# A change to a kernel

A Trainium2 kernel in raw Bass. Each change is traced through the code before it is run; then its result is given, and at the end why.

## The inputs

From the reference program:

~~~python
D_MODEL = 1024
BATCH = 1
SEQ = 256
DEPTH = 4
N_MIXERS = 3
N_MLA_LAYERS = (DEPTH + 2) // 3
N_SWA_LAYERS = (DEPTH + 1) // 3
N_FOX_LAYERS = DEPTH // 3
BLOCK = 128
NEG_INF = -1e30
RMS_EPS = 1e-6
LN_EPS = 1e-5
DEEPNORM_ALPHA = (2 * DEPTH) ** 0.25
DEEPNORM_BETA = (8 * DEPTH) ** -0.25
MLA_HEADS = 16
MLA_NOPE_DIM = 64
MLA_ROPE_DIM = 32
MLA_V_DIM = 64
MLA_Q_RANK = 384
MLA_KV_RANK = 256
ROPE_THETA = 10000.0
MLA_WIDTH = MLA_HEADS * MLA_V_DIM
MLA_IN = MLA_Q_RANK + MLA_KV_RANK + MLA_ROPE_DIM + MLA_WIDTH
SWA_Q_HEADS = 16
SWA_KV_HEADS = 4
SWA_GROUP = SWA_Q_HEADS // SWA_KV_HEADS
SWA_HEAD_DIM = 64
WINDOW = 128
SWA_WIDTH = SWA_Q_HEADS * SWA_HEAD_DIM
SWA_KV_WIDTH = SWA_KV_HEADS * SWA_HEAD_DIM
SWA_IN = 2 * SWA_WIDTH + 2 * SWA_KV_WIDTH
FOX_HEADS = 16
FOX_HEAD_DIM = 64
FOX_WIDTH = FOX_HEADS * FOX_HEAD_DIM
FOX_IN = 4 * FOX_WIDTH + FOX_HEADS
DEPTH_2 = 1
POOL_WINDOWS = (2, 4, 8, 16)
POOL_GROUPS = len(POOL_WINDOWS)
POOL_WIDTH = D_MODEL // 2
EPS = 1e-6
def setup_inputs(seed=0):
    out = dict(first_inputs(seed))
    for name, value in second_inputs(seed + 1).items():
        if name != "x":
            out[name + "_2"] = value
    return out
def setup_inputs(seed=0):
    import zlib
    import numpy as np
    out = dict(_drawn_inputs(seed))
    spreads = {}
    factors = {'mla_q_norm': 8.0,
     'mla_kv_norm': 8.0,
     'swa_sinks': 8.0,
     'b_ada_2': 4.449,
     'norm_mix_g_2': 8.0,
     'pool_scale_2': 3.227,
     'norm_ffn_g_2': 23.878,
     'norm_final_g_2': 7.813}
    for name, (base, spread) in spreads.items():
        noise = np.random.default_rng([zlib.crc32(name.encode()), seed]).standard_normal(out[name].shape)
        drawn = base * np.exp(spread * noise) if base else spread * noise
        out[name] = jnp.asarray(drawn.astype(out[name].dtype))
    for name, factor in factors.items():
        out[name] = (out[name] * factor).astype(out[name].dtype)
    return out
~~~

## The kernel

This version passes the check below. Parts that the changes do not touch are left out, as marked.

~~~python
import concourse.bass as bass
import numpy as np
from concourse import mybir
from contextlib import ExitStack
F32 = mybir.dt.float32
F32R = mybir.dt.float32r
U32 = mybir.dt.uint32
BF16 = mybir.dt.bfloat16
ALU = mybir.AluOpType
ACT = mybir.ActivationFunctionType
AX = mybir.AxisListType
P = 128
S = 256
B = S // P
D = 1024
KD = D // P
DEPTH = 4
ALPHA = float((2 * DEPTH) ** 0.25)
# ... lines 19 to 21 left out
HEADS = 16
HD = 64
Q_RANK, KV_RANK, ROPE = 384, 256, 32
MLA_DK = HD + ROPE
MLA_IN = Q_RANK + KV_RANK + ROPE + D
LATENT = Q_RANK + KV_RANK
MLA_GATE = LATENT + ROPE
# ... lines 29 to 31 left out
MOBA_HEADS = 8
# ... lines 33 to 35 left out
PG = len(POOL_WINDOWS)
# ... lines 37 to 41 left out
COLS = 512
CK = 4
CHUNK = CK * COLS
PIECE = CHUNK // 2
PACE = 15
PK = CK // 2
RAW = 2
RING = 4
# ... lines 50 to 55 stand in the diff
ARENA = NKEYS * S
X_TOK = 22528
REST = X_TOK + B * D
KEPT = [("ident", P), ("iota", NKEYS), ("zeros", P)]
# ... lines 60 to 100 left out
class Unit:
    def __init__(self, plan, kind, dst, how, ktiles=KD, cols=COLS, pieces=0, k0=0, col0=0, tiles=4, width=P, pair=None, at=0,
                 block=None, after=()):
        self.kind, self.dst, self.how = kind, dst, how
        self.ktiles, self.cols, self.pieces, self.k0, self.col0 = ktiles, cols, pieces, k0, col0
        self.tiles, self.width = tiles, width
        self.n = len(plan)
        self.at, self.block = at, block
        projected = [u.pair for u in plan if u.pair < PAIRS]
        self.pair = pair if pair is not None else PAIRS - 1 - projected[-1] if projected else 0
        same = [u for u in plan if u.pair == self.pair]
        self.before = after[0] if after else same[-1] if same else None
        last = plan[-1].count if plan else {"act": 0, "dve": 0}
        self.count = dict(last)
        self.pieces_done = (plan[-1].pieces_done if plan else 0) + pieces
        self.fulls = (plan[-1].fulls if plan else 0) + (pieces == 0)
        self.part_count = []
        for engine, _ in how:
            engines = ("act", "dve") if engine == "both" else (engine,)
            for e in engines:
                self.count[e] += 1
            self.part_count.append({e: self.count[e] for e in engines})
# ... lines 123 to 129 stand in the diff
          pool_w_in, pool_scale_in, aug_in, keys_in, x_spill, mod_rows, out):
    n_chunks = stream.shape[0]
    with ExitStack() as ctx:
        def sb(name, shape, dt=F32):
            return ctx.enter_context(nc.sbuf_tensor(name, shape, dt))
        def sem(name):
            return ctx.enter_context(nc.semaphore(name))
        raw = sb("raw", [P, RAW, CHUNK])
        w_hi = sb("w_hi", [P, RING, PIECE], F32R)
        w_lo = sb("w_lo", [P, RING, PIECE], F32R)
        xT_hi = sb("xT_hi", [P, KD, S], F32R)
        xT_lo = sb("xT_lo", [P, KD, S], F32R)
        arena = sb("arena", [P, ARENA])
# ... lines 143 to 159 left out
        banks = ctx.enter_context(nc.psum_tensor("banks", [P, 8, COLS], F32))
        def const(name):
            names = [n for n, _ in TABLES]
            a = sum(n for _, n in TABLES[:names.index(name)])
            n = dict(TABLES)[name]
            if a < KEPT_W:
                return kept[:, a:a + n]
            return arena[:, REST + a - KEPT_W:REST + a - KEPT_W + n]
        def cut(at, *dims):
            n = int(np.prod(dims))
            v = arena[:, at:at + n]
            if len(dims) == 1:
                return v
            names = "abc"[:len(dims)]
            spec = {names[k]: dims[k] for k in range(1, len(dims))}
            return v.rearrange(f"p ({' '.join(names)}) -> p {' '.join(names)}", **spec)
        def bank_of(unit, part):
            return banks[:, 2 * unit.pair + unit.at + part, :]
        def third_bank(L):
            return 2 * L["late"][1].pair + 1
        def score_bank(h, third):
            if third is None or h < 4:
                return banks[:, 4 + h % 2]
            return banks[:, (4, third, 5)[(h - 4) % 3]]
        ident = const("ident")
# ... lines 185 to 192 stand in the diff
        forget_mask = cut(11264, HEADS, 3, P)
        slope_mask = cut(11264, HEADS, 3 * P)
        forget = cut(10240, 3, S)[0:HEADS]
        ada_sum = [cut(21824, COLS), cut(32256, COLS), cut(26624, COLS)]
        moba = dict(mod=cut(0, 6, D), h=cut(6144, B, D), u=cut(8192, B, AW), q=cut(9216, B, AW), k=cut(10240, B, AW),
                    v=cut(11264, B, AW), gates=cut(12288, B, 2 * D), qT=cut(16384, 4, S), kT=cut(17408, 4, S),
                    o=cut(18432, B, AW), diffT=cut(20480, PG, S), m=cut(6144, B, D), pw=cut(26112, PG, P),
                    tmp=cut(27136, 4, MOBA_HEADS, 8), ps=cut(27392, PG),
# ... lines 201 to 224 left out
        plan = []
        def turn_units(dstT, tiles, width=P, how=COPY2, t_at=0):
            found = []
            for t0 in range(0, tiles, 4):
                n = min(4, tiles - t0)
                cuts = [(t_at + t0, t_at + t0 + min(n, 2))] + ([(t_at + t0 + 2, t_at + t0 + n)] if n > 2 else [])
                dst = [cut if dstT is None else dstT[0:width, cut[0]:cut[1]] for cut in cuts]
                found.append(Unit(plan, "turn", dst, how[:len(dst)], col0=t0, tiles=n, width=width))
            return found
        def split_turn_units(tiles, t_at=0):
            return turn_units(None, tiles, how=SPLIT2, t_at=t_at)
# ... lines 236 to 245 stand in the diff
            first = Unit(plan, "token", [x_tok[:, b, 0:COLS] for b in range(B)], [("dve", how)] * B, pieces=4)
            last = Unit(plan, "token", [x_tok[:, 0, COLS:D]], [("dve", how)], col0=COLS)
            other = Unit(plan, "token", [x_tok[:, 1, COLS:D]], [("dve", how)], col0=COLS, pieces=4, pair=last.pair, at=1,
                         after=(last.before,))
            return [first, last, other]
        def block_turn_units(closing, blocks=range(B), earlier=()):
            found = []
            for b in blocks:
                for half in range(2):
                    after = (earlier[half],) if earlier else (closing[0],) if closing else (None,)
                    found.append(Unit(plan, "turn", [(4 * half, 4 * half + 4, b)], [("both", "split")], col0=4 * half,
                                      pair=closing[0].pair if closing else b, at=half, block=b, after=after))
# ... lines 258 to 261 left out
        layers = []
        for l in range(DEPTH):
            kind = ("mla", "swa", "fox")[l % 3]
            L = dict(kind=kind, l=l)
            if l == 0:
                L["xT"] = block_turn_units(None)
            else:
                L["xT"] = layers[-1]["next"]
# ... lines 270 to 279 stand in the diff
            elif kind == "swa":
                L["gate"] = token_units(attn["gate"], D, SILU2)
                L["kv"] = [Unit(plan, "mixed", [attn["kT"][:, 0:2], attn["v"][:, :, 0:256]], COPY2, pieces=4)]
                L["q"] = feature_units(attn["qT"], KD, [("act", "scaled"), ("dve", "scaled")])
# ... lines 284 to 332 left out
        kept_loaded = sem("kept_loaded")
        x_loaded = [sem(f"x_loaded{b}") for b in range(B)]
        tables_loaded, ln_loaded, norm_loaded = sem("tables_loaded"), sem("ln_loaded"), sem("norm_loaded")
        spilled, keys_loaded, end_loaded = sem("spilled"), sem("keys_loaded"), sem("end_loaded")
        piece_hi, piece_lo, hidden_hi, hidden_lo = sem("piece_hi"), sem("piece_lo"), sem("hidden_hi"), sem("hidden_lo")
        fox_loaded, moba_loaded, g2_loaded = sem("fox_loaded"), sem("moba_loaded"), sem("g2_loaded")
        piece_landed = [sem(f"piece_landed{s}") for s in range(RAW * CK // PK)]
        piece_used, unit_full = sem("piece_used"), sem("unit_full")
        evac_act, evac_dve = sem("evac_act"), sem("evac_dve")
        x_ready, x_half, h_half = sem("x_ready"), sem("x_half"), sem("h_half")
        ln_used = sem("ln_used")
        dve_order, act_order = sem("dve_order"), sem("act_order")
# ... lines 345 to 351 stand in the diff
        out_full, out_taken, gated_heads = sem("out_full"), sem("out_taken"), sem("gated_heads")
        f_abs, f_exp, f_ready = sem("f_abs"), sem("f_exp"), sem("f_ready")
        f_stored, f_spread, f_masked = sem("f_stored"), sem("f_spread"), sem("f_masked")
        c_loaded, mod_stored, mod_loaded = sem("c_loaded"), sem("mod_stored"), sem("mod_loaded")
        bada_loaded, sum_cleared, ada_used = sem("bada_loaded"), sem("sum_cleared"), sem("ada_used")
        ada_summed = sem("ada_summed")
        c_silu, h_ready, merged_ready = sem("c_silu"), sem("h_ready"), sem("merged_ready")
        eps_ready = sem("eps_ready")
        shifted_ready, exp_ready, pick_ready = sem("shifted_ready"), sem("exp_ready"), sem("pick_ready")
        a_taken = sem("a_taken")
        wf_split = sem("wf_split")
        key_matched = sem("key_matched")
        hot_ready, g_full, g_taken = sem("hot_ready"), sem("g_full"), sem("g_taken")
        rms_ready, half_ready, root_ready, gained = sem("rms_ready"), sem("half_ready"), sem("root_ready"), sem("gained")
        stored = sem("stored")
        first_block, end_ready = sem("first_block"), sem("end_ready")
        evac_sem = {"act": evac_act, "dve": evac_dve}
        def wait_full(eng, unit):
            if unit.pieces:
                eng.wait_ge(piece_used, unit.pieces_done)
            else:
                eng.wait_ge(unit_full, unit.fulls)
        def wait_put(eng, units):
            for e in ("act", "dve"):
                counts = [part[e] for u in units for part in u.part_count if e in part]
                if counts:
                    eng.wait_ge(evac_sem[e], max(counts))
        def half_raw(s):
            return raw[:, s // 2, (s % 2) * PIECE:(s % 2 + 1) * PIECE]
        part_of_piece = []
        for unit in plan:
            for n in range(unit.pieces):
                if unit.kind in ("token", "feature", "mixed") and unit.ktiles > PK * n:
                    part_of_piece.append((min(PK, unit.ktiles - PK * n), unit.cols))
                else:
                    part_of_piece.append((PK, COLS))
        def used(view, piece):
            ktiles, cols = part_of_piece[piece]
# ... lines 390 to 395 stand in the diff
        n_pieces = 2 * (n_chunks - DEPTH * ADA_CHUNKS)
        FIRST_U = n_pieces - 2 * NKEYS
        FIRST_V = n_pieces - NKEYS
        HALF = NKEYS // 2
        PICK_EXP, PICK_TURNED = 13, 14
        @block.sync
        def _(sp):
            sp.dma_start(x_tok[:, 0], x_in[0:P, :]).then_inc(x_loaded[0], 16)
            split, summed, at = 0, 0, 0
            freed = []
            for L in layers:
# ... lines 407 to 411 left out
                at = out_chunks[-1] + 1
# ... lines 413 to 429 left out
            for n in (0, 1, 2, 3, 4, 5, 8, 9, 10, 11, 12, 13, 14, 15, 6, 7):
                for half in range(2):
                    sp.wait_ge(*freed[-2 * RAW])
                    s = len(freed) % (2 * RAW)
                    sp.dma_start(half_raw(s), stream[at + n][:, half * PIECE:(half + 1) * PIECE]).then_inc(piece_landed[s], 16)
# ... lines 435 to 437 left out
            with sp.Fori(at // RAW, n_chunks // RAW) as turn:
                for s in range(RAW):
                    for half in range(2):
                        sp.wait_ge(piece_lo, 2 * RAW * turn - 2 * RAW + 2 * s + half + 1 - 2 * DEPTH * ADA_CHUNKS)
                        sp.dma_start(half_raw(2 * s + half), stream[RAW * turn + s][:, half * PIECE:(half + 1) * PIECE]).then_inc(
# ... lines 443 to 449 left out
        def _(pool):
            def load(dst, src, signal):
                pool.dma_start(dst, src).then_inc(signal, 16)
# ... lines 453 to 456 left out
            def gate_heads(l):
# ... lines 458 to 464 left out
                if L["kind"] == "swa":
                    for taken, lo, hi in SWA_GROUPS:
                        pool.wait_ge(out_taken, HEADS * l + taken)
                        for b in range(B):
                            mine, by = (x[:, b, HD * (lo // 8 * 8):HD * (lo // 8 * 8 + 8)].rearrange("p (a n) -> p a n", a=2)[
                                :, :, HD * (lo % 8):HD * (lo % 8 + hi - lo)] for x in (o, gate))
                            ins = pool.tensor_tensor(mine, mine, by, ALU.mult)
                        ins.then_inc(gated_heads, 1)
                else:
                    for lo, hi in GATE_GROUPS:
                        pool.wait_ge(out_taken, HEADS * l + hi)
                        mine = o[:, :, lo * HD:hi * HD]
# ... lines 477 to 487 stand in the diff
                pool.tensor_tensor(tmp[1], x2, sin, ALU.mult)
                pool.tensor_tensor(tmp[2], x2, cos, ALU.mult)
                pool.tensor_tensor(tmp[3], x1, sin, ALU.mult).then_inc(queries_turned, 1)
                pool.wait_ge(queries_turned, turned[0] + 1)
                pool.tensor_tensor(x1, tmp[0], tmp[1], ALU.subtract)
                pool.tensor_tensor(x2, tmp[2], tmp[3], ALU.add).then_inc(queries_turned, 1)
                turned[0] += 2
                pool.wait_ge(queries_turned, turned[0])
# ... lines 496 to 501 left out
            for l in range(DEPTH):
# ... lines 503 to 509 left out
                if layers[l]["kind"] == "swa":
                    wait_full(pool, layers[l - 1]["oT"][1])
                    pool.wait_ge(tables_loaded, 16)
                    for h in range(HEADS):
                        slope = float(2.0 ** (-8.0 * (h + 1) / HEADS))
                        pool.tensor_scalar(slope_mask[:, h], const("dist"), -slope, None, ALU.mult).then_inc(slopes_ready, 1)
                if layers[l]["kind"] == "fox":
                    sums = x_spill[0:2].rearrange("a b n -> (a b n)")
                    pool.wait_ge(f_ready, 1)
                    pool.dma_start(sums.rearrange("(h t) -> h t", t=S), forget[:, 0]).then_inc(f_stored, 16)
                    pool.wait_ge(f_stored, 16)
                    spread = sums.rearrange("(h t) -> h t", t=S).partition_broadcast(P)
                    for part, block in ((1, 0), (2, 1)):
# ... lines 523 to 532 stand in the diff
                    load(moba["mod"][:, 0:3].rearrange("p a n -> p (a n)"), rows(mod_rows[0, 0:3 * D]), mod_loaded)
                    load(gain, rows(g2_in[0]), g2_loaded)
                    load(moba["pw"], pool_w_in, moba_loaded)
                    load(moba["ps"], pool_scale_in, moba_loaded)
                for i in range(ADA_UNITS):
                    n = ADA_UNITS * l + i
                    wait_put(pool, [layers[l]["ada"][i // 2]])
# ... lines 540 to 561 left out
        def _(pe):
            piece = [0]
            def bank_free(unit):
                if unit.before is not None and unit.pair < PAIRS:
                    wait_put(pe, [unit.before])
            def take_piece(ahead=0):
                pe.wait_ge(piece_lo, piece[0] + ahead + 1)
# ... lines 569 to 573 left out
            def parts_product(out, stationary, moving, first, last, **k):
                pe.matmul(out, stationary[0], moving[0], start=first, stop=False, **k)
                pe.matmul(out, stationary[0], moving[1], start=False, stop=False, **k)
                return pe.matmul(out, stationary[1], moving[0], start=False, stop=last, **k)
            def project(unit, late=()):
                bank_free(unit)
                two = [bank_of(unit, 0), bank_of(unit, 1)]
                k = 0
                for _ in range(unit.pieces):
# ... lines 583 to 585 left out
                    for kt in range(min(PK, unit.ktiles - k)):
                        first, last = k == 0, k == unit.ktiles - 1
                        a = unit.k0 + k
                        if unit.kind == "token":
# ... lines 590 to 595 stand in the diff
                                                   [x[:, kt, t * P:(t + 1) * P] for x in w], [xT_hi[:, a], xT_lo[:, a]],
                                                   first and t % 2 == 0, last, skip_group_check=True)
                        else:
                            for t in range(2):
# ... lines 600 to 607 left out
            def block_products(unit, block, bank, w, k, kt):
                first, last = k == 0, k == KD - 1
                x = [part[:, k, block * P:(block + 1) * P] for part in (xT_hi, xT_lo)]
                return parts_product(bank[:, 0:unit.cols], x, [part[:, kt, 0:unit.cols] for part in w], first, last,
                                     skip_group_check=True)
# ... lines 613 to 636 left out
            def turn(unit, src):
                bank_free(unit)
                if unit.block is not None:
                    for t in range(unit.tiles):
                        c = (unit.col0 + t) * P
                        mm = pe.transpose(bank_of(unit, 0)[:, t * P:(t + 1) * P], src[:, unit.block, c:c + P], ident)
                    mm.then_inc(unit_full, 1)
                    return
                for t in range(unit.tiles):
                    for b in range(B):
                        c = (unit.col0 + t) * unit.width
                        mm = pe.transpose(bank_of(unit, t // 2)[0:unit.width, (t % 2) * S + b * P:(t % 2) * S + (b + 1) * P],
                                          src[:, b, c:c + unit.width], ident)
                mm.then_inc(unit_full, 1)
# ... lines 651 to 721 left out
            def attention(heads, q, k, v, ada=(), late=(), beside=(), gated=None, third=None):
                g0 = heads_done[0]
                late_pair[0] = late
                def turn_probs(h):
                    g = g0 + h
                    pe.wait_ge(probs_ready, g + 1)
                    if g >= 2:
                        pe.wait_ge(out_taken, g - 1)
                    for c in range(3):
                        mm = pe.transpose(banks[:, 6 + g % 2, c * P:(c + 1) * P], probs[:, g % 2, c * P:(c + 1) * P], ident)
                    mm.then_inc(probsT_full, 1)
                def outputs(h):
                    g = g0 + h
                    pe.wait_ge(probsT_ready, g + 1)
                    o = banks[:, 6 + g % 2, 3 * P:3 * P + 2 * HD]
                    pt = probsT[:, g % 2]
                    pe.matmul(o[:, 0:HD], pt[:, 0:P], v(h, 0), start=True, stop=True, skip_group_check=True)
                    pe.matmul(o[:, HD:2 * HD], pt[:, P:2 * P], v(h, 0), start=False, stop=False, skip_group_check=True)
                    pe.matmul(o[:, HD:2 * HD], pt[:, 2 * P:3 * P], v(h, 1), start=False, stop=True,
                              skip_group_check=True).then_inc(out_full, 1)
                for i in range(heads + 2):
                    if i == 0 and i in ada:
                        wait_put(pe, late[:1])
                        ada_chunk(0)
                    if beside and i == 2:
                        wait_put(pe, late)
                    if third is not None and i >= 3:
                        if i % 2 and i + 1 < heads:
                            pair_scores(i + 1, q, k, third)
                    elif i != 1 and max(i + 1, 2) < heads:
                        scores(max(i + 1, 2), q, k)
                    if i and i in ada:
                        wait_put(pe, late)
                        ada_chunk(ada.index(i))
                    if 1 <= i <= heads:
                        turn_probs(i - 1)
                    if i == heads + 1 and gated is not None:
                        turn_gated(gated[0], 0, gated[1])
                    if i >= 2:
                        outputs(i - 2)
                    if 0 <= i - 2 < 4 * len(beside):
                        project_half(beside[(i - 2) // 4], (i - 2) % 4)
                heads_done[0] += heads
            def open_layer(unit, turned, ready, count, src, between=None):
                def turn_block(b):
                    for half in range(2):
                        pe.wait_ge(ready, count + 2 * b + half + 1)
# ... lines 769 to 781 left out
            for L in layers:
# ... lines 783 to 787 left out
                    open_first(opening, L["xT"])
                if L["kind"] == "mla":
                    for u in L["w_in"][1:]:
                        project(u)
# ... lines 792 to 817 stand in the diff
                    for u in L["gate"][1:] + L["kv"] + L["q"][:1]:
                        project(u)
                    wait_put(pe, L["kv"] + L["q"][:1])
                    def half(h):
                        return HD * (h // SWA_GROUP % 2)
                    def queries(n):
                        h = SWA_ORDER[n]
                        return attn["qT"][half(h):half(h) + HD, h // 8 * 4 + h % 4]
                    def keys(n):
# ... lines 827 to 836 left out
                else:
# ... lines 838 to 849 left out
                    queries = lambda h: attn["qT"][HD * (h % 2):HD * (h % 2 + 1), h // 2]
                    keys = lambda h: attn["kT"][HD * (h % 2):HD * (h % 2 + 1), h // 2]
# ... lines 852 to 859 left out
                project_closing(L["out"][1:])
            open_layer(M["u"][0], M["hT"], h_half, 0, moba["h"], lambda: ada_rows(DEPTH - 1))
            for u in M["q"] + M["k"] + M["gates"][:2]:
                project(u)
# ... lines 864 to 870 stand in the diff
            bank_free(unit)
            pe.wait_ge(moba_loaded, 48)
            wait_put(pe, M["u"])
            for g in range(PG):
# ... lines 875 to 880 left out
            wait_put(pe, M["qT"] + M["kT"])
            queries = lambda h: moba["qT"][HD * (h % 2):HD * (h % 2 + 1), h // 2]
            keys = lambda h: moba["kT"][HD * (h % 2):HD * (h % 2 + 1), h // 2]
# ... lines 884 to 988 left out
        def _(act):
            order = [0]
            def link(ins):
                order[0] += 1
# ... lines 993 to 1008 stand in the diff
                evacuate_only(unit)
                split_ahead(unit.pieces_done)
            def evacuate_only(unit):
                for part, (engine, how) in enumerate(unit.how):
                    if engine == "dve":
                        continue
                    wait_full(act, unit)
                    dst = unit.dst[part]
# ... lines 1017 to 1026 stand in the diff
                        for t in range(2):
                            ins = act.activation(xT_hi[:, dst[0] + t], bank_of(unit, part)[:, t * S:(t + 1) * S], ACT.Copy,
                                                 scale=moba["ps"][:, dst[0] + t:dst[0] + t + 1])
                        ins.then_inc(evac_act, 1)
                        continue
                    n = int(np.prod(dst.shape[1:]))
                    src = bank_of(unit, part)[0:dst.shape[0], 0:n]
                    if len(dst.shape) == 3:
                        src = src.rearrange("p (a n) -> p a n", a=dst.shape[1])
                    if how == "scaled":
                        act.activation(dst, src, ACT.Copy, scale=HD ** -0.5).then_inc(evac_act, 1)
                        continue
                    fn = {"copy": ACT.Copy, "split": ACT.Copy, "silu": ACT.Silu, "sigmoid": ACT.Sigmoid}[how]
                    act.activation(dst, src, fn).then_inc(evac_act, 1)
            heads_done = [0]
            def attention(heads, kind, last=None, mix=None, beside=()):
                g0 = heads_done[0]
                before = beside[0].pieces_done - beside[0].pieces if beside else 0
                for i in range(heads + 1):
                    if i < heads:
                        g = g0 + i
                        act.wait_ge(max_ready, g + 1)
                        if g >= 2:
                            act.wait_ge(probsT_full, g - 1)
                        if g >= 4:
                            act.wait_ge(out_taken, g - 3)
                        if kind == "swa":
                            act.activation(sink_exp[:, g % 4], neg_max[:, g % 4], ACT.Exp, bias=sink[:, SWA_ORDER[i]:SWA_ORDER[i] + 1])
                        for b, (lo, hi) in enumerate(((0, P), (P, 3 * P))):
                            ins = act.activation(probs[:, g % 2, lo:hi], s_sb[:, g % 2, lo:hi], ACT.Exp, scale=-1.0,
                                                 bias=neg_max[:, g % 4, b:b + 1], accum_out=row_sum[:, g % 4, b:b + 1])
                        ins.then_inc(probs_ready, 1)
                    if i == 1 and last is not None:
                        evacuate_only(last)
                    if i == 1 and mix is not None:
                        evacuate_only(mix)
                        split_ahead(mix.pieces_done)
                    if i >= 1:
                        g = g0 + i - 1
                        act.wait_ge(probsT_full, g + 1)
                        if g >= 2:
                            act.wait_ge(out_full, g - 1)
                        act.activation(probsT[:, g % 2], banks[:, 6 + g % 2, 0:384], ACT.Copy).then_inc(probsT_ready, 1)
                    if i == 2 and last is not None and not beside:
                        split_ahead(last.pieces_done)
                    if beside and i >= 4 and i % 2 == 0:
                        split_ahead(before + i // 2 - 1)
                heads_done[0] += heads
# ... lines 1075 to 1088 left out
            for L in layers:
# ... lines 1090 to 1097 left out
                if L["kind"] == "mla":
                    for u in L["w_in"][0:2]:
                        evacuate(u)
                    wait_put(act, L["w_in"][0:2])
                    for b in range(B):
                        for a, (lo, hi) in enumerate(((0, Q_RANK), (Q_RANK, LATENT))):
                            link(act.activation(mla["o"][:, b, 0:hi - lo], mla["h"][:, b, lo:hi], ACT.Square,
                                                accum_out=small[:, 8 + 2 * a + b:9 + 2 * a + b]))
                    link(act.activation(small[:, 12:14], small[:, 8:10], ACT.Sqrt, bias=small[:, 5:6], scale=1.0 / Q_RANK))
                    act.activation(small[:, 14:16], small[:, 10:12], ACT.Sqrt, bias=small[:, 5:6],
# ... lines 1108 to 1114 stand in the diff
                    for b, u in enumerate(L["q_up"][1:]):
# ... lines 1116 to 1131 stand in the diff
                    for u in L["gate"] + L["kv"] + L["q"][:1]:
                        evacuate(u)
                    split_ahead(L["late"][1].pieces_done - 1)
                else:
# ... lines 1136 to 1249 left out
            act.activation(y_end[:, 0], y_end[:, 0], ACT.Copy, scale=small[:, 2:3]).then_inc(rms_ready, 1)
            act.wait_ge(root_ready, 2)
            act.wait_ge(gained, 2)
            act.activation(y_end[:, 1, 0:COLS], y_end[:, 1, 0:COLS], ACT.Copy, scale=small[:, 3:4]).then_inc(half_ready, 1)
        @block.vector
        def _(dve):
            order = [0]
            def link(ins):
                order[0] += 1
                ins.then_inc(dve_order, 1)
                dve.wait_ge(dve_order, order[0])
            def note(ins):
                order[0] += 1
                ins.then_inc(dve_order, 1)
# ... lines 1264 to 1275 stand in the diff
                    split_next()
            def evacuate(unit):
                split_ahead(unit.pieces_done - 1)
                evacuate_only(unit)
                split_ahead(unit.pieces_done)
            def evacuate_only(unit):
                for part, (engine, how) in enumerate(unit.how):
# ... lines 1283 to 1285 left out
                    dst = unit.dst[part]
                    bank = bank_of(unit, part)
                    if engine == "both":
                        dve.wait_ge(evac_act, unit.part_count[part]["act"])
                        lo, hi = dst[0:2]
                        n = P if len(dst) == 3 else S
                        block = slice(dst[2] * P, (dst[2] + 1) * P) if len(dst) == 3 else slice(0, S)
                        if how == "split":
                            ins = dve.tensor_tensor(xT_lo[:, lo:hi, block], bank[:, 0:(hi - lo) * n].rearrange("p (a n) -> p a n", a=hi - lo),
                                                    xT_hi[:, lo:hi, block].bitcast(F32), ALU.subtract)
                        else:
                            dve.wait_ge(moba_loaded, 48)
                            for t in range(2):
                                ins = dve.scalar_tensor_tensor(out=xT_lo[:, lo + t], in0=bank[:, t * S:(t + 1) * S],
# ... lines 1300 to 1310 stand in the diff
                    if len(dst.shape) == 3:
                        src = src.rearrange("p (a n) -> p a n", a=dst.shape[1])
                    if how == "copy":
                        ins = dve.tensor_copy(dst, src)
                    elif how == "three_parts":
# ... lines 1316 to 1318 left out
                        ins = dve.tensor_tensor(picked[:, 4], g_rest, picked[:, 3], ALU.subtract)
                    elif how == "scaled":
                        ins = dve.tensor_scalar(dst, src, HD ** -0.5, None, ALU.mult)
                    elif how == "residual":
                        ins = dve.scalar_tensor_tensor(out=dst, in0=dst, scalar=ALPHA, in1=src, op0=ALU.mult, op1=ALU.add)
                    elif how == "add_bias":
                        ins = dve.tensor_scalar(dst, src, bf[:, 0:1], None, ALU.add)
# ... lines 1326 to 1328 left out
                    elif how == "gate_attn":
                        dve.wait_ge(evac_dve, unit.part_count[part]["dve"] - 1)
# ... lines 1331 to 1333 left out
                    elif how == "gate1":
                        dve.wait_ge(evac_dve, unit.part_count[part]["dve"] - 1)
                        link(dve.tensor_tensor(gated[:, 0], src, moba["mod"][:, 2, unit.col0:unit.col0 + COLS], ALU.mult))
                        ins = dve.tensor_tensor(dst, dst, gated[:, 0], ALU.add)
                    ins.then_inc(evac_dve, 1)
# ... lines 1339 to 1495 left out
            for L in layers:
# ... lines 1497 to 1507 left out
                if L["kind"] == "mla":
# ... lines 1509 to 1521 left out
                    for b in range(B):
                        kr = mla["h"][:, b, LATENT:MLA_GATE]
                        rotate(kr[:, 0:16], kr[:, 16:32], const("mcos")[:, 16 * b:16 * b + 16], const("msin")[:, 16 * b:16 * b + 16],
                               [mla["tmp"][:, t, 0] for t in range(4)], None)
                    dve.sem_inc(k_roped, 1)
                    evacuate(L["w_in"][2])
# ... lines 1528 to 1541 stand in the diff
                    attention(HEADS, "mla", float(MLA_DK ** -0.5), mla["o"], l, queries_left)
                elif L["kind"] == "swa":
                    for u in L["gate"]:
                        evacuate(u)
# ... lines 1546 to 1812 left out
    def product(w, tiles=KD, cols=None):
# ... lines 1814 to 1884 left out
~~~

## The check

Each version is built for the chip and then run in the instruction-level simulator with its race detector on. The run must end, and the outputs must be finite and agree with the reference within bounds. A version can fail by a data race, a semaphore race, a deadlock, NaN or inf, wrong values, a read of memory that it has not written, or a refusal by the build. The simulator fills memory that was never written with NaN and refuses most reads of bytes that still belong to an earlier tile. The race detector takes semaphore waits and drains, with what follows from them, as order. Queue order serves between TensorE's matmuls and transposes, except in the row-tile case below; on another engine it does not order a compute instruction's write after an earlier compute instruction's read, whatever the distance. It also counts as data races, when nothing orders them, two engines on one PSUM bank and 32-partition quadrant, reads included; two matmuls from different row tiles of one tiling mode into one bank and quadrant; and two Pool instructions in which different Q7 cores both read or both write the same 16 partitions, the cores being counted from each operand's start partition. A wait on an engine's compute instruction covers its earlier compute instructions. Most reads of SBUF or PSUM bytes last written under another tensor's name are refused, padding included.

## Change 1, to the kernel above

~~~diff
--- before.py
+++ after.py
@@ -50,6 +50,7 @@
 PAIRS = 2
 ADA_UNITS = 6 * D // COLS // DEPTH
 CHUNK_ORDER = dict(swa=((6, 10), (4, 6), (0, 4)), fox=((8, 10), (0, 8), (12, 16), (10, 12)))
+ROPE_GROUPS = tuple((n * COLS // MLA_DK, (n + 1) * COLS // MLA_DK) for n in range(3))
 GATE_GROUPS = ((0, 4), (4, 8), (8, 12), (12, 15), (15, 16))
 SWA_ORDER = (0, 4, 1, 5, 2, 6, 3, 7, 8, 12, 9, 13, 10, 14, 11, 15)
 SWA_GROUPS = ((4, 0, 2), (8, 2, 4), (12, 8, 10), (14, 10, 11), (16, 11, 12))
@@ -123,7 +124,7 @@
         plan.append(self)
 COPY2 = [("act", "copy"), ("dve", "copy")]
 SILU2 = [("act", "silu"), ("act", "silu")]
-HEADS2 = [("act", "keys_values"), ("dve", "keys_values")]
+KEYS_VALUES = [("act", "keys"), ("dve", "copy")]
 SPLIT2 = [("both", "split"), ("both", "split")]
 SIGM2 = [("act", "sigmoid"), ("act", "sigmoid")]
 def build(nc, x_in, stream, table_in, bands_in, ln_in, mla_norm_in, sinks_in, wf_in, bf_in, c_in, bada_in, g2_in,
@@ -185,8 +186,8 @@
         x_tok = cut(X_TOK, B, D)
         ln_gb = cut(28928, 2, D)
         gain = cut(31232, D)
-        mla = dict(h=cut(0, B, MLA_IN), q=cut(3392, B, HEADS * MLA_DK), kv=cut(6464, B, HEADS * 2 * HD),
-                   k=cut(10560, B, HEADS * MLA_DK), qT=cut(13632, HEADS, S), kT=cut(17728, HEADS, S),
+        mla = dict(h=cut(0, B, MLA_IN), q=cut(3392, B, HEADS * MLA_DK), v=cut(6464, B, D), krT=cut(8512, 1, S),
+                   qT=cut(13632, HEADS, S), kT=cut(17728, HEADS, S),
                    o=cut(10560, B, D), tmp=cut(27200, 4, HEADS, 16), g=cut(28224, LATENT))
         attn = dict(qT=cut(0, KD, S), kT=cut(2048, KD, S), v=cut(4096, B, D), gate=cut(6144, B, D),
                     o=cut(8192, B, D))
@@ -236,10 +237,6 @@
         def token_units(dst, width, how=COPY2, pieces=4, at=None, **k):
             return [Unit(plan, "token", [dst[:, b, c:min(c + COLS, width)] for b in range(B)], how,
                          cols=min(COLS, width - c), pieces=pieces, **k) for c in (range(0, width, COLS) if at is None else at)]
-        def heads_of(b, lo, hi):
-            k = mla["k"][:, b].rearrange("p (h d) -> p h d", d=MLA_DK)[:, lo:hi, 0:HD]
-            v = mla["kv"][:, b].rearrange("p (h d) -> p h d", d=2 * HD)[:, lo:hi, HD:]
-            return k, v
         def feature_units(dst, tiles, how=COPY2):
             return [Unit(plan, "feature", [dst[:, t:t + 2], dst[:, t + 2:t + 4]], how, pieces=4) for t in range(0, tiles, 4)]
         def closing_units(how):
@@ -270,10 +267,11 @@
             if kind == "mla":
                 L["w_in"] = token_units(mla["h"], MLA_IN)
                 L["cT"] = split_turn_units(5)
+                L["krT"] = [Unit(plan, "turn", [mla["krT"][0:ROPE, 0:1]], [("act", "copy")], tiles=1, width=ROPE, pair=L["cT"][1].pair,
+                                 at=1, after=(L["cT"][1].before,))]
                 L["q_up"] = token_units(mla["q"], HEADS * MLA_DK, ktiles=3, pieces=2)
-                L["kv_up"] = [Unit(plan, "token", [heads_of(b, c, c + COLS // P) for b in range(B)], HEADS2, pieces=1, ktiles=2, k0=3)
-                              for c in range(0, HEADS, COLS // P)]
-                L["kT"] = turn_units(mla["kT"], HEADS, MLA_DK)
+                L["kv_up"] = [Unit(plan, "latent", [mla["kT"][0:HD, h:h + 4], mla["v"][:, :, h * HD:(h + 4) * HD]], KEYS_VALUES,
+                                   pieces=1, ktiles=2, k0=3) for h in range(0, HEADS, 4)]
                 L["qT"] = turn_units(mla["qT"], HEADS, MLA_DK)
                 L["late"] = L["qT"][2:]
                 L["oT"] = split_turn_units(KD)
@@ -345,7 +343,7 @@
         var_ready, dev_ready = sem("var_ready"), sem("dev_ready")
         squares_ready, latent_ready, gate_silu = sem("squares_ready"), sem("latent_ready"), sem("gate_silu")
         q_roped, k_roped, k_built = sem("q_roped"), sem("k_roped"), sem("k_built")
-        queries_turned = sem("queries_turned")
+        queries_turned, rope_placed = sem("queries_turned"), sem("rope_placed")
         scores_full, max_ready = sem("scores_full"), sem("max_ready")
         slopes_ready = sem("slopes_ready")
         probs_ready, probsT_full, probsT_ready = sem("probs_ready"), sem("probsT_full"), sem("probsT_ready")
@@ -390,6 +388,13 @@
             if (ktiles, cols) == (PK, COLS):
                 return view
             return view.rearrange("p (k n) -> p k n", n=COLS)[:, 0:ktiles, 0:cols]
+        latent_piece = {unit.pieces_done - 1 for unit in plan if unit.kind == "latent"}
+        def columns(view, piece, landed=False):
+            if piece >= len(part_of_piece):
+                return view
+            if piece in latent_piece:
+                return view.rearrange("p (a c d) -> p a c d" if landed else "p (c a d) -> p a c d", c=2, d=HD)
+            return used(view, piece)
         block = ctx.enter_context(nc.Block())
         ADA_CHUNKS = ADA_UNITS * KD // CK
         ADA_LANDED = 16 * DEPTH * ADA_CHUNKS // RAW
@@ -477,11 +482,11 @@
                         pool.tensor_tensor(mine, mine, gate[:, :, lo * HD:hi * HD], ALU.mult).then_inc(gated_heads, 1)
                 pool.wait_ge(gated_heads, len(GATE_GROUPS) * (l + 1))
             turned = [0]
-            def rotate_queries(b):
-                q = mla["q"][:, b].rearrange("p (h d) -> p h d", d=MLA_DK)
+            def rotate_queries(b, lo, hi):
+                q = mla["q"][:, b].rearrange("p (h d) -> p h d", d=MLA_DK)[:, lo:hi]
                 x1, x2 = q[:, :, HD:HD + 16], q[:, :, HD + 16:]
-                cos, sin = (const(name)[:, 16 * b:16 * b + 16].unsqueeze(1).broadcast_to([P, HEADS, 16]) for name in ("mcos", "msin"))
-                tmp = [mla["tmp"][:, t] for t in range(4)]
+                cos, sin = (const(name)[:, 16 * b:16 * b + 16].unsqueeze(1).broadcast_to([P, hi - lo, 16]) for name in ("mcos", "msin"))
+                tmp = [mla["tmp"][:, t, lo:hi] for t in range(4)]
                 if turned[0]:
                     pool.wait_ge(queries_turned, turned[0])
                 pool.tensor_tensor(tmp[0], x1, cos, ALU.mult)
@@ -523,10 +528,12 @@
                         load(forget_mask[:, :, part], spread[:, :, block * P:(block + 1) * P], f_spread)
                 if layers[l]["kind"] == "mla":
                     pool.wait_ge(tables_loaded, 16)
-                    pool.wait_ge(k_roped, l // 3 + 1)
-                    wait_put(pool, layers[l]["q_up"])
-                    for b in range(B):
-                        rotate_queries(b)
+                    wait_put(pool, layers[l]["krT"])
+                    load(mla["kT"][HD:MLA_DK], mla["krT"][0:ROPE, 0].unsqueeze(1).broadcast_to([ROPE, HEADS, S]), rope_placed)
+                    for u, (lo, hi) in zip(layers[l]["q_up"], ROPE_GROUPS):
+                        wait_put(pool, [u])
+                        for b in range(B):
+                            rotate_queries(b, lo, hi)
                     pool.sem_inc(q_roped, 1)
                 gate_heads(l)
                 if l == DEPTH - 1:
@@ -590,6 +597,16 @@
                             for b in range(B):
                                 mm = parts_product(two[b][:, 0:unit.cols], [x[:, a, b * P:(b + 1) * P] for x in (xT_hi, xT_lo)],
                                                    [x[:, kt, 0:unit.cols] for x in w], first, last)
+                        elif unit.kind == "latent":
+                            for t in range(2):
+                                mm = parts_product(two[0][:, t * S:(t + 1) * S],
+                                                   [x[:, 0, kt * 256 + t * P:kt * 256 + (t + 1) * P] for x in w],
+                                                   [xT_hi[:, a], xT_lo[:, a]], first and t == 0, last, skip_group_check=True)
+                            for b in range(B):
+                                mm = parts_product(two[1][:, b * 256:(b + 1) * 256],
+                                                   [x[:, a, b * P:(b + 1) * P] for x in (xT_hi, xT_lo)],
+                                                   [x[:, 1, kt * 256:(kt + 1) * 256] for x in w], first and b == 0, last,
+                                                   skip_group_check=True)
                         elif unit.kind == "feature":
                             for t in range(4):
                                 mm = parts_product(two[t // 2][:, (t % 2) * S:(t % 2 + 1) * S],
@@ -792,26 +809,26 @@
                     pe.wait_ge(latent_ready, l // 3 + 1)
                     for u in L["cT"]:
                         turn(u, mla["h"])
+                    pe.wait_ge(k_roped, l // 3 + 1)
+                    for u in L["krT"]:
+                        turn(u, mla["h"][:, :, LATENT:MLA_GATE])
                     wait_put(pe, L["cT"][:1])
                     for u in L["q_up"]:
                         project(u)
                     wait_put(pe, L["cT"])
                     for u in L["kv_up"]:
                         project(u)
-                    pe.wait_ge(k_built, l // 3 + 1)
-                    for u, ready in zip(L["kT"], L["kv_up"]):
-                        wait_put(pe, [ready])
-                        turn(u, mla["k"])
                     pe.wait_ge(q_roped, l // 3 + 1)
                     for u in L["qT"][:2]:
                         turn(u, mla["q"])
-                    wait_put(pe, L["kT"] + L["qT"][:1])
+                    wait_put(pe, L["kv_up"] + L["qT"][:1])
+                    pe.wait_ge(rope_placed, 16 * (l // 3 + 1))
                     queries, keys = lambda h: mla["qT"][0:MLA_DK, h], lambda h: mla["kT"][0:MLA_DK, h]
                     first_scores(queries, keys)
                     for u in L["qT"][2:]:
                         turn(u, mla["q"])
                     wait_put(pe, L["qT"][1:2])
-                    attention(HEADS, queries, keys, lambda h, b: mla["kv"][:, b, 2 * HD * h + HD:2 * HD * (h + 1)],
+                    attention(HEADS, queries, keys, lambda h, b: mla["v"][:, b, HD * h:HD * (h + 1)],
                               ada=(0, 5, 7, 9, 11, 13), late=L["late"], gated=(l, mla["o"]))
                     o = mla["o"]
                 elif L["kind"] == "swa":
@@ -864,7 +881,7 @@
             pe.wait_ge(q_roped, 3)
             for u in M["qT"]:
                 turn(u, moba["q"])
-            pe.wait_ge(k_built, 3)
+            pe.wait_ge(k_built, 1)
             for u in M["kT"]:
                 turn(u, moba["k"])
             unit = M["diffT"][0]
@@ -993,16 +1010,16 @@
                 ins.then_inc(act_order, 1)
                 act.wait_ge(act_order, order[0])
             done = [0]
-            def split_piece(p, s, ada_landed=ADA_LANDED, part=lambda view: view):
+            def split_piece(p, s, ada_landed=ADA_LANDED, part=lambda view, landed=False: view):
                 act.wait_ge(piece_landed[s], 4 * p + 16 + ada_landed)
-                act.activation(part(w_hi[:, s]), part(half_raw(s)), ACT.Copy).then_inc(piece_hi, 1)
+                act.activation(part(w_hi[:, s]), part(half_raw(s), True), ACT.Copy).then_inc(piece_hi, 1)
             def split_ahead(pieces):
                 while done[0] < pieces + RING:
                     if done[0] >= RING:
                         act.wait_ge(piece_used, done[0] - RING + 1)
                     earlier = sum(done[0] >= L["out"][0].pieces_done - L["out"][0].pieces + RING for L in layers)
                     split_piece(done[0] // RING * RING, done[0] % RING, earlier * ADA_LANDED // DEPTH,
-                                lambda view: used(view, done[0]) if done[0] < len(part_of_piece) else view)
+                                lambda view, landed=False: columns(view, done[0], landed))
                     done[0] += 1
             def evacuate(unit):
                 split_ahead(unit.pieces_done - 1)
@@ -1017,10 +1034,11 @@
                     if how == "split":
                         block = slice(dst[2] * P, (dst[2] + 1) * P) if len(dst) == 3 else slice(0, S)
                         dst = xT_hi[:, dst[0]:dst[1], block]
-                    if how == "keys_values":
-                        src = bank_of(unit, part).rearrange("p (h d) -> p h d", d=2 * HD)
-                        act.activation(dst[0], src[:, :, 0:HD], ACT.Copy)
-                        act.activation(dst[1], src[:, :, HD:], ACT.Copy).then_inc(evac_act, 1)
+                    if how == "keys":
+                        for odd in range(2):
+                            src = bank_of(unit, part)[HD * odd:HD * (odd + 1)].rearrange("p (a n) -> p a n", a=2)
+                            ins = act.activation(dst.rearrange("p (a c) n -> p a c n", c=2)[:, :, odd], src, ACT.Copy)
+                        ins.then_inc(evac_act, 1)
                         continue
                     if how == "pool_scale":
                         act.wait_ge(moba_loaded, 48)
@@ -1108,7 +1126,7 @@
                                    scale=1.0 / KV_RANK).then_inc(squares_ready, 1)
                     evacuate(L["w_in"][2])
                     split_ahead(L["w_in"][3].pieces_done - 2)
-                    for u in L["w_in"][3:] + L["cT"]:
+                    for u in L["w_in"][3:] + L["cT"] + L["krT"]:
                         evacuate_only(u)
                     evacuate(L["q_up"][0])
                     wait_put(act, L["w_in"])
@@ -1116,16 +1134,7 @@
                         ins = act.activation(mla["h"][:, b, MLA_GATE:], mla["h"][:, b, MLA_GATE:], ACT.Silu)
                         evacuate(u)
                     ins.then_inc(gate_silu, 1)
-                    act.wait_ge(k_roped, l // 3 + 1)
-                    for b, u in enumerate(L["kv_up"]):
-                        if b < B:
-                            kh = mla["k"][:, b].rearrange("p (h d) -> p h d", d=MLA_DK)
-                            ins = act.activation(kh[:, :, HD:],
-                                                 mla["h"][:, b, LATENT:MLA_GATE].unsqueeze(1).broadcast_to([P, HEADS, ROPE]), ACT.Copy)
-                            if b == B - 1:
-                                ins.then_inc(k_built, 1)
-                        evacuate(u)
-                    for u in L["kT"] + L["qT"]:
+                    for u in L["kv_up"] + L["qT"]:
                         evacuate(u)
                 elif L["kind"] == "swa":
                     act.wait_ge(fox_loaded, 48)
@@ -1264,12 +1273,12 @@
             def settle():
                 dve.wait_ge(dve_order, order[0])
             done = [0]
-            def split_rest(s, part=lambda view: view):
-                dve.tensor_tensor(part(w_lo[:, s]), part(half_raw(s)), part(w_hi[:, s].bitcast(F32)),
+            def split_rest(s, part=lambda view, landed=False: view):
+                dve.tensor_tensor(part(w_lo[:, s]), part(half_raw(s), True), part(w_hi[:, s].bitcast(F32)),
                                   ALU.subtract).then_inc(piece_lo, 1)
             def split_next():
                 dve.wait_ge(piece_hi, done[0] + 1)
-                split_rest(done[0] % RING, lambda view: used(view, done[0]) if done[0] < len(part_of_piece) else view)
+                split_rest(done[0] % RING, lambda view, landed=False: columns(view, done[0], landed))
                 done[0] += 1
             def split_ahead(pieces):
                 while done[0] < pieces + RING:
@@ -1300,11 +1309,6 @@
                                                                scalar=moba["ps"][:, lo + t:lo + t + 1],
                                                                in1=xT_hi[:, lo + t].bitcast(F32), op0=ALU.mult, op1=ALU.subtract)
                         ins.then_inc(evac_dve, 1)
-                        continue
-                    if how == "keys_values":
-                        src = bank.rearrange("p (h d) -> p h d", d=2 * HD)
-                        dve.tensor_copy(dst[0], src[:, :, 0:HD])
-                        dve.tensor_copy(dst[1], src[:, :, HD:]).then_inc(evac_dve, 1)
                         continue
                     n = int(np.prod(dst.shape[1:]))
                     src = bank[0:dst.shape[0], 0:n]
@@ -1528,14 +1532,10 @@
                     split_ahead(L["w_in"][3].pieces_done - 2)
                     for u in L["w_in"][3:] + L["cT"]:
                         evacuate_only(u)
-                    for u in L["q_up"]:
+                    for u in L["q_up"] + L["kv_up"]:
                         evacuate(u)
-                    for u in L["kv_up"]:
-                        evacuate(u)
-                    for u in L["kT"] + L["qT"][:2]:
+                    for u in L["qT"][:2]:
                         evacuate_only(u)
-                        if u is L["kT"][1]:
-                            split_ahead(u.pieces_done)
                     def queries_left():
                         for u in L["qT"][2:]:
                             evacuate(u)
~~~

### Trace

1. Hunks, in order.
   - `ROPE_GROUPS`: head ranges for each q_up unit.
   - `KEYS_VALUES` replaces `HEADS2`.
   - The mla arena map gains `v` and `krT` and loses `kv` and `k`.
   - `heads_of` is removed.
   - The plan gains unit `krT` and `latent` units, and loses the `kT` turns.
   - Semaphore `rope_placed` is added.
   - `columns` and `latent_piece` permute the split pieces.
   - Pool `rotate_queries` takes head ranges; Pool issues a DMA into `kT[64:96]`.
   - PE gains a latent branch and a krT turn, with new waits. The moba `k_built` wait drops from 3 to 1.
   - ACT gains a `keys` evacuation and loses the k build.
   - DVE loses `keys_values` and one `split_ahead`.

2. Rope groups. n=0,1,2 gives (0,5), (5,10), (10,16), ending at columns 480, 960 and 1536. The q_up units end at 512, 1024 and 1536. Head 5 starts at 480 in unit 0 and ends at 576 in unit 1, and group 1 runs after both waits. Group 0 touches columns below 480 while units 1 and 2 write 512 and up, so they are disjoint. Between calls, `queries_turned` is waited at each call's end, so the tmp slices are ordered.

3. Arena map. `v` is 6464..8512, `krT` 8512..8768, `o` 10560..12608, `qT` 13632..17728, `kT` 17728..21824. Nothing overlaps except `o` with the former `k`, which is gone. For layer 3, attn `o` (8192..10240) was turned by PE before the out projections, and krT's evacuation follows later PE work.

4. Unit pairs. With w_in on p, 1-p, p, 1-p, cT takes p and 1-p, and krT shares pair 1-p with `at=1`. `cT[1]` has one tile, so it uses only part 0, bank 2(1-p). krT uses bank 2(1-p)+1, last used by `w_in[3]`, and `after=(L["cT"][1].before,)` makes `bank_free` wait for exactly that unit. Next come q_up on p, 1-p, p; kv_up on 1-p, p, 1-p, p; qT on 1-p, p, 1-p, p. Four kT units were removed, so qT and `third_bank` keep their parity.

5. Does q_up[1] overwrite the bank of cT[1] before DVE has read it? Its `before` is now krT, whose `part_count` holds only act. `wait_put(pe, L["cT"])` comes after q_up. The ACT read of cT[1] precedes krT's ACT read. For DVE, let W be `w_in[3].pieces_done`. `split_ahead(W - 2)` leaves done = W+2, so only q_up[0]'s two pieces are split before the cT evacuation. q_up[1]'s first piece, index W+2, is split by DVE inside `evacuate(q_up[0])`, after both cT evacuations. PE's `take_piece` wait on `piece_lo` for W+3 therefore covers DVE's read, because a wait on an engine's compute instruction covers its earlier compute instructions. The gap in the pair wait is closed by the piece wait; the call of `take_piece` inside `project` is left out, but its place ahead of the products is forced by the data.

6. krT contents. `turn` takes t=0, b=0,1, c=0: transposes of `h[:, b, 640:672]` into `[0:32, b*128:...]`. The evacuation has n=256 and rearranges with a=1 onto `krT[0:32,0:1]`. PE waits `k_roped` at l//3+1, incremented by DVE before `evacuate(L["w_in"][2])`, so no cycle forms. ACT takes krT after cT, as the plan counts it; DVE skips it since it has no dve part.

7. Removed Pool wait on `k_roped`. DVE's key rotation uses `tmp[:, t, 0]`, and Pool group 0 writes the same slots. Pool first does `wait_put(pool, krT)`: ACT's evacuation follows PE's transpose, which follows `k_roped`. That chain supplies the order.

8. The DMA. Source is `[32,16,256]` with a step of 0 on heads; destination is `kT[64:96]`, same shape, partitions in dim 0, each element named once. The Trainium skill's DMA page allows a source to repeat. Completion adds 16, and PE waits 16 then 32 before scores. The layer 3 DMA is ordered behind layer 0's reads, since PE's layer 3 transpose follows them. krT is not rewritten before PE has waited for the first DMA.

9. Piece permutation. A kv_up piece is 2 k-tiles of 4 heads of (64 key, 64 value): landed view a=8, c=2, d=64. The written view `(c a d)` puts keys at 0..511 and values at 512..1023, with a = 4*kt + head. The latent branch reads `x[:, 0, kt*256 + t*P]`: for kt=1, t=1 columns 384..511, heads 2 and 3 of tile 1. Values at kt=1 are `x[:, 1, 256:512]`. Both match. `latent_piece` holds `pieces_done - 1`, right for units of one piece. Three free dims are within the three-dimensional tensor_tensor patterns, and ACT and DVE use the same view of `w_hi`.

10. PSUM flags. Keys: the t=0 first product has start=True, clearing the bank; t=1 at columns 256..511 starts with clear bits and overwrites. kt=1 accumulates. Values do the same with b. The PSUM page's rule for disjoint columns in one bank fits. a = 3+kt reads xT tiles 3 and 4, behind the full cT wait.

11. Keys evacuation. Partitions 0..63 of half t hold head 2t, and 64..127 hold 2t+1. `dst` viewed as `(a c)`, index odd, receives heads 2a+odd from `bank[64*odd:...]`, shape [64,2,256] on both sides. The shift from partitions 64 to 0 starts on a quadrant boundary. DVE copies the neighbouring bank into `v` as [128,2,256]. ACT and DVE thus stay in different banks.

12. Readers. PE waits all of `kv_up` on both engines, `qT[:1]` and `rope_placed` before `first_scores`. kT rows 0..63 come from ACT, rows 64..95 from the DMA, all 16 heads. `mla["v"][:, b, 64h:64h+64]` is covered by the same wait.

13. Removed splits. DVE's `evacuate(kv_up[3])` already ends at pieces_done+4, and qT adds no pieces, so the dropped `split_ahead` had nothing to do. ACT's counts agree.

14. `k_built`: the old 3 was two mla increments plus moba's one. With the mla ones gone, 1 remains; moba's own increment is in left-out lines, but the old count fixes it. `q_roped` still gets one per mla layer, matching its unchanged 3.

15. Weighing: no fault was found in banks, counts, layouts or coverage. The riskiest new access is q_up[1]'s write into cT[1]'s bank, closed by `pe.wait_ge(piece_lo, ...)` behind DVE's program order. The forecast is that the version passes.

Verdict before the run: it passes the check (chance of passing: 84 in 100).

### Result

The version passed the check. It also gave the right result on a Trainium2 chip.

## Why change 1 passed

A near version read memory that it had not written, or went out of bounds:

~~~text
RuntimeError: Attempt to read data for sbuf tensor arena (id: 11) accessed memory that's partially uninitialized
~~~

From that version to this one:

~~~diff
--- before.py
+++ after.py
@@ -51,5 +51,5 @@
 ADA_UNITS = 6 * D // COLS // DEPTH
 CHUNK_ORDER = dict(swa=((6, 10), (4, 6), (0, 4)), fox=((8, 10), (0, 8), (12, 16), (10, 12)))
-ROPE_GROUPS = tuple((-(-n * COLS // MLA_DK), -(-(n + 1) * COLS // MLA_DK)) for n in range(3))
+ROPE_GROUPS = tuple((n * COLS // MLA_DK, (n + 1) * COLS // MLA_DK) for n in range(3))
 GATE_GROUPS = ((0, 4), (4, 8), (8, 12), (12, 15), (15, 16))
 SWA_ORDER = (0, 4, 1, 5, 2, 6, 3, 7, 8, 12, 9, 13, 10, 14, 11, 15)
~~~

The change splits Pool's query rotation into three groups, each started after one more `q_up` unit. `wait_put(pool, [u])` covers only the columns written so far: 512, then 1024, then 1536. A head is `MLA_DK` = 96 columns wide, so unit edges cut heads 5 and 10. Rounding down gives groups (0, 5), (5, 10) and (10, 16), whose last columns end at 480, 960 and 1536. Every group therefore lies inside the units already waited for.

The near version rounded up: (0, 6), (6, 11), (11, 16). Head 5 spans columns 480 to 576, and its rotary part is 544 to 576, wholly in the second unit. `rotate_queries(b, lo, hi)` would read it after the first unit's wait alone. Head 10's rotary part, 1024 to 1056, has the same fault one unit later.

The message names `arena` and "partially uninitialized". It does not name the read; likely it is layer 0's first group, where heads 0 to 4 are written and the rotary part of head 5 is not yet. The only differing line is `ROPE_GROUPS`. The rule comes from the code's column arithmetic and the checker's refusal of unwritten memory. On a chip the early read would be equally unordered, though that version was not run there.

The trace in hindsight. The forecast was right. Step 2 decided it: it put head 5 at columns 480 to 576 across two units and showed that group 1 runs after both waits, which is exactly what the near version broke. It did not work out head 10, whose span 960 to 1056 falls in group 2, after all three waits. Step 15 named another access as riskiest, the write into `cT[1]`'s bank; step 5's recount of that, with W+2 pieces split before the `cT` evacuation, holds. Steps 5 and 14 rested partly on left-out lines, the call of `take_piece` and moba's own `k_built` increment. The pass is consistent with both.

To carry over. When a consumer is split into groups that each wait for one more producer unit, and items straddle unit edges, compute every group's last column against the columns written so far; round the group's end down.
